# A change to a kernel

A Trainium2 kernel in Tile. Each change is traced through the code before it is run; then its result is given, and at the end why.

## The inputs

From the reference program:

~~~python
D_MODEL = 1024
BATCH = 1
SEQ = 256
DEPTH = 2
GRID_W = 64
CTX_LEN = 256
EPS = 1e-6
NEG_INF = -1e30
CHUNK = 128
SGU_GROUPS = 4
SGU_CH = 128
SGU_WIDTH = SGU_GROUPS * SGU_CH
HEAD_DIM = 64
N_Q_HEADS = 8
N_KV_HEADS = 2
Q_PER_KV = N_Q_HEADS // N_KV_HEADS
ATTN_WIDTH = N_Q_HEADS * HEAD_DIM
KV_WIDTH = N_KV_HEADS * HEAD_DIM
WINDOW = 128
ATTN_BLOCK = 128
ATTN_SCALE = HEAD_DIM ** -0.5
ROPE_BASE = 10000.0
ROPE_FREQS = HEAD_DIM // 4
EVEN_SPLITS = (SGU_WIDTH, 2 * SGU_WIDTH, 2 * SGU_WIDTH + ATTN_WIDTH, 2 * SGU_WIDTH + ATTN_WIDTH + KV_WIDTH)
IN_EVEN = 2 * SGU_WIDTH + ATTN_WIDTH + 2 * KV_WIDTH
MIX_EVEN = SGU_WIDTH + ATTN_WIDTH
D_RNN = 1280
LRU_BLOCKS = 10
LRU_BLOCK = D_RNN // LRU_BLOCKS
CONV_W = 4
CONV_LEFT = 2
LRU_C = 8.0
D_FF = 2816
N_EXPERTS = 8
TOP_K = 2
N_EVEN = (DEPTH + 1) // 2
N_ODD = DEPTH // 2
kernel_name = "hybrid_sgu_swa_rglru_moe_dit_block"
~~~

The reference program's inputs, by name, type and shape:

~~~text
x: float32 [1, 256, 1024]
c: float32 [1, 1024]
ctx: float32 [1, 256, 1024]
c_ctx: float32 [1024]
ada_w_e: float32 [1, 1024, 6144]
ada_b_e: float32 [1, 6144]
norm1_e: float32 [1, 1024]
norm2_e: float32 [1, 1024]
w_in_e: float32 [1, 1024, 1792]
sgu_w: float32 [1, 4, 128, 128]
sgu_b: float32 [1, 4, 128]
attn_sink: float32 [1, 8]
w_out_e: float32 [1, 1024, 1024]
ffn_w1: float32 [1, 1024, 2816]
ffn_w3: float32 [1, 1024, 2816]
ffn_w2: float32 [1, 2816, 1024]
ada_w_o: float32 [1, 1024, 6144]
ada_b_o: float32 [1, 6144]
norm1_o: float32 [1, 1024]
norm2_o: float32 [1, 1024]
w_in_o: float32 [1, 1024, 2560]
conv_w: float32 [1, 4, 1280]
conv_b: float32 [1, 1280]
lru_wa: float32 [1, 2, 10, 128, 128]
lru_ba: float32 [1, 2, 1280]
lru_wx: float32 [1, 2, 10, 128, 128]
lru_bx: float32 [1, 2, 1280]
lru_lambda: float32 [1, 2, 1280]
w_out_o: float32 [1, 1280, 1024]
router_w: float32 [1, 1024, 8]
moe_w1: float32 [1, 8, 1024, 2816]
moe_w3: float32 [1, 8, 1024, 2816]
moe_w2: float32 [1, 8, 2816, 1024]
final_norm: float32 [1024]
~~~

## The kernel

This version passes the check below. Parts that the changes do not touch are left out, as marked.

~~~python
import math
from contextlib import ExitStack
import numpy as np
import concourse.bass as bass
import concourse.tile as tile
from concourse import mybir
from concourse._compat import with_exitstack
from concourse.bass import ds
F32 = mybir.dt.float32
F32R = mybir.dt.float32r
I32 = mybir.dt.int32
U32 = mybir.dt.uint32
# ... lines 13 to 16 left out
P = 128
D = 1024
KT = D // P
NT = 4
# ... lines 21 to 23 left out
NB = 10
# ... lines 25 to 31 left out
C_ONE = C_LT + 128
C_SLOT = C_ONE + 128
C_E8 = C_SLOT + 128
C_TOT = C_E8 + 8
C_MASK = C_TOT
C_COS = C_MASK + 256
C_SIN = C_COS + 256
C_ID = C_SIN + 256
C_ALL = C_ID + 128
def shape_constants():
    c = np.zeros((P, C_ALL), np.float32)
    c[:, C_ID:C_ID + 128] = np.eye(P)
# ... lines 44 to 56 left out
    for p in range(P):
        dd = p % 64
        axis, half, f = dd // 32, (dd // 16) % 2, dd % 16
        ang = (pos[axis] * freqs[f]).astype(np.float32)
        c[p, C_COS:C_COS + 256] = np.cos(ang)
        c[p, C_SIN:C_SIN + 256] = np.sin(ang) * (1.0 if half else -1.0)
    c[:, C_SLOT:C_SLOT + 128] = i[None, :]
    c[:, C_E8:C_E8 + 8] = np.arange(8)
    return c
class Stream:
    def __init__(self, nc, units, slots, hslots, tag):
        self.nc, self.units, self.slots, self.hslots, self.tag = nc, units, slots, hslots, tag
        self.halves = [(i, j) for i, u in enumerate(units) if u["cut"] for j in range(2)]
# ... lines 70 to 77 stand in the diff
                return
            pool, tag = pool
            t = pool.tile([P, 2048], F32, tag=tag, name=f"raw{self.tag}{i}")
            for dst, src in self.units[i]["parts"](t):
                self.nc.sync.dma_start(dst, src)
            self.rt[i] = t
            self.n_dma += 1
    def pump(self):
        self.pump_dma()
        while self.n_split < len(self.halves):
            i, j = self.halves[self.n_split]
            pool, before = self.hslots(self.n_split)
            if i >= self.n_dma or pool is None or before is not None and before >= self.n_used:
                return
            h, l = [pool.tile([P, 1024], F32R, tag=k, name=f"{k}{self.tag}{i}{j}") for k in ("wh", "wl")]
            for hv, lv, src in self.units[i]["cut"](h, l, self.rt[i], j):
                sp = (self.nc.scalar.copy(hv, src),
                      self.nc.vector.tensor_tensor(lv, src, hv.bitcast(F32), op=ALU.subtract))
                if self.behind:
                    self.behind(*sp)
            self.hl[i, j] = (h, l)
            self.n_split += 1
            if j == 1:
                del self.rt[i]
                self.freed.add(i)
                self.pump_dma()
    def get(self, *keys, n=1, pump=True):
        self.n_used += self.cur
        self.cur = n
        if pump:
            self.pump()
        r = []
        for _ in range(n):
            i = self.n_get
            assert self.units[i]["key"] in keys, (self.units[i]["key"], keys)
            r.append(self.hl.pop((i, self.n_half)))
            self.n_half += 1
            if self.n_half == 2:
                self.n_half, self.n_get = 0, i + 1
        return r if n > 1 else r[0]
    def get_raw(self, key):
        i = self.n_get
        assert self.units[i]["key"] == key, (self.units[i]["key"], key)
# ... lines 121 to 124 left out
        return self.rt.pop(i)
    def done_raw(self):
        self.freed.add(self.n_get - 1)
# ... lines 128 to 130 left out
def by_columns(h, l, r, j):
    src = r.rearrange("p (k f) -> p k f", k=8)[:, :, 128 * j:128 * j + 128]
    return [tuple(t.rearrange("p (k f) -> p k f", k=8) for t in (h, l)) + (src,)]
def kunit(key, w, k0, nk, c0, ncol, cut=by_rows):
    def parts(t):
        dst = t[:, :nk * ncol].rearrange("p (k f) -> p k f", k=nk)
        src = w[k0 * P:(k0 + nk) * P, c0:c0 + ncol].rearrange("(k p) f -> p k f", p=P)
        return [(dst, src)]
# ... lines 139 to 141 left out
def views(hl, nk):
    return tuple(t.rearrange("p (k f) -> p k f", k=nk) for t in hl)
@with_exitstack
def tile_block(ctx, tc, a, out):
    nc = tc.nc
    V, S, T = nc.vector, nc.scalar, nc.tensor
    HALF_FF = D_FF // 256
    GW = [512] * 5 + [256]
    units = []
    we, wo = a["ada_w_e"][0], a["ada_w_o"][0]
    def ada_units(name, w, n):
        for u in range(2):
            units.append(kunit((name, n, u), w, 4 * u, 4, 512 * n, 512, None))
    def q_cut(h, l, r, j):
        src = r.rearrange("p (k a h d) -> p k a h d", k=4, a=2, h=4)[:, 2 * j:2 * j + 2]
        hv, lv = [t.rearrange("p (k h a d) -> p k h a d", k=2, h=4, a=2) for t in (h, l)]
        return [(hv[:, :, :, i], lv[:, :, :, i], src[:, :, i]) for i in range(2)]
    def woe_unit(u):
        w = a["w_out_e"][0]
        def parts(t):
            r = []
            for c in range(2):
                for i in range(2):
                    r0 = 512 + 256 * i + 64 * (2 * u + c)
                    r.append((t[64 * i:64 * i + 64, D * c:D * c + D], w[r0:r0 + 64, :]))
            return r
        return dict(key=("woe", 2 + u), parts=parts, cut=by_rows)
    def lru_unit(b):
        def parts(t):
            r = []
            for d in range(2):
                for j, w in enumerate((a["lru_wa"][0], a["lru_wx"][0])):
                    o = 256 * (2 * d + j)
                    r.append((t[:, o:o + 256].rearrange("p (h f) -> p h f", h=2),
                              w[d, 2 * b:2 * b + 2].rearrange("h p f -> p h f")))
            return r
        return dict(key=("lru", b), parts=parts, cut=None)
    def moe_p_units(e, g, w1, w3):
        r = []
        for nm, w in (("m1", w1), ("m3", w3)):
            if GW[g] == 512:
                r += [kunit((nm, e, g, u), w, 4 * u, 4, 512 * g, 512) for u in range(2)]
            else:
                r.append(kunit((nm, e, g, 0), w, 0, 8, 512 * g, 256))
        return r
    def moe_o_units(e, g, w2):
        return [kunit(("m2", e, g, u), w2, 4 * g + 2 * u, 2, 0, D) for u in range(GW[g] // 256)]
# ... lines 189 to 208 stand in the diff
            units += [cunit(("f1", g), f1, 256 * g), cunit(("f3", g), f3, 256 * g)]
            ada_units("ao", wo, AO[g])
        if g > 0:
            units.append(kunit(("f2", g - 1), f2, 2 * (g - 1), 2, 0, D))
    ada_units("ao", wo, AO[HALF_FF])
    ODD = [("gate", 0), ("gate", 1), ("rec", 0), ("gate", 2), ("lru", 0), ("rec", 1), ("rec", 2), ("lru", 1), ("gate", 3), ("rec", 3), ("lru", 2), ("rec", 4), ("lru", 3), ("gate", 4), ("lru", 4)]
    for k, b in ODD:
        units.append(lru_unit(b) if k == "lru" else cunit((k, b), wio, (D_RNN if k == "rec" else 0) + 256 * b))
    WHOLE = 3
    units += [kunit(("woo", b), a["w_out_o"][0], 2 * b, 2, 0, D, by_rows if b >= WHOLE else None)
              for b in range(NB // 2)]
    n_dense = len(units)
    steps = [(e, g) for e in range(NE) for g in range(6)]
    for k in range(len(steps) + 1):
        if k < len(steps):
            e, g = steps[k]
            units += moe_p_units(e, g, m1[e], m3[e])
        if k > 0:
            e, g = steps[k - 1]
            units += moe_o_units(e, g, m2[e])
# ... lines 229 to 231 left out
    cp = ctx.enter_context(tc.tile_pool(name="const", bufs=1))
    small = ctx.enter_context(tc.tile_pool(name="small", bufs=2))
    rawp = ctx.enter_context(tc.tile_pool(name="raw", bufs=NRAW))
    hlp = ctx.enter_context(tc.tile_pool(name="hl", bufs=HA))
    pp = ctx.enter_context(tc.tile_pool(name="ps", bufs=1, space=PSUM))
    ctr = [0]
    def nm(s):
        ctr[0] += 1
        return f"{s}_{ctr[0]}"
    def bank(tag, bufs):
        return pp.tile([P, 512], F32, tag=tag, bufs=bufs, name=nm(tag))
    def mm():
        return bank("mm", 4)
    def tr():
        return bank("tr", 2)
# ... lines 247 to 250 left out
    def mm3(dst, aH, aL, bH, bL, start, stop):
        T.matmul(dst, aH, bH, start=start, stop=False)
        T.matmul(dst, aH, bL, start=False, stop=False)
        return T.matmul(dst, aL, bH, start=False, stop=stop)
    rawB, hlB = [], []
    def slots(i):
# ... lines 257 to 260 left out
        before = i - NRAW_MOE if m >= NRAW_MOE else None
# ... lines 262 to 265 left out
        return (lp, "xn"), before
    h_dense = 2 * sum(u["cut"] is not None for u in units[:n_dense])
# ... lines 268 to 278 left out
    st = Stream(nc, units, slots, hslots, "")
    CT = cp.tile([P, C_TOT], F32, name="CT")
    ident = cp.tile([P, P], F32, name="ident")
    VT = cp.tile([P, 3, P], F32, name="VT")
    AB = cp.tile([P, 2, 2, 2, KT], F32, name="AB")
    Xl = cp.tile([P, 2, D], F32, name="Xl")
    gates = {}
    gates["ao", 5, 0] = cp.tile([P, D], F32, name="gate_o5")
    rwA = cp.tile([P, KT, NE], F32, name="rwA")
    lgB, cnt_p = [cp.tile([P, NE], F32, name=k) for k in ("lgB", "cntp")]
    G, M, M1, M2, pos, lg, mx, mf = [cp.tile([P, 2, NE], F32, name=k)
                                     for k in ("G", "M", "M1", "M2", "pos", "lg", "mxr", "mfr")]
# ... lines 291 to 296 stand in the diff
        return lp.tile(shape, dt, tag=tag, name=nm(tag))
    esA = ctx.enter_context(ExitStack())
    cpA = esA.enter_context(tc.tile_pool(name="constA", bufs=1))
    gates["ao", 2, 0] = cpA.tile([P, D], F32, name="gate_o2")
    rw = cpA.tile([P, KT, NE], F32, name="rw")
    esG = esA.enter_context(ExitStack())
    gpE = esG.enter_context(tc.tile_pool(name="gateE", bufs=1))
    Xc = gpE.tile([P, 2, D], F32, name="Xc")
    act = cpA.tile([P, KT, 32], F32, name="act")
    def xt(t):
        return Xl[:, t, :] if t < 2 else Xc[:, t - 2, :]
    def ada_mm(name, n):
        p = po()
        for u in range(2):
            w = st.get_raw((name, n, u)).rearrange("p (k f) -> p k f", k=4)
            for g in range(4):
                T.matmul(p[32 * g:32 * g + 32, :], act[:, 4 * u + g, :], w[:, g, :],
                         start=(u == 0), stop=(u == 1))
            st.done_raw()
        s = gpE.tile([P, 512], F32, tag="adas", bufs=2, name=nm("adas"))
        V.tensor_copy(s, p)
        return s
    def ada_fin(name, n, s, streams=(0, 1)):
        layer = 0 if name == "ae" else 1
        sec, half = n // 2, n % 2
        if sec in (2, 5):
            sl = slice(512 * half, 512 * half + 512)
            for s_ in streams:
                g = gates[name, sec, s_]
                p = tr()
                T.matmul(p, CT[:, C_SELB + 128 * s_:C_SELB + 128 * s_ + 128], s, start=True, stop=True)
                V.tensor_tensor(g[:, sl], p, g[:, sl], op=ALU.add)
            return
        p = tr()
        for j in range(4):
            T.matmul(p[:, 2 * j:2 * j + 2], s[:, 128 * j:128 * j + 128], CT[:, C_SEL2:C_SEL2 + 2],
                     start=True, stop=True)
        which, c0 = sec // 3, 4 * half
        bias = VT[:, layer, 8 * sec + c0:8 * sec + c0 + 4]
        pv = p[:, 0:8].rearrange("p (j s) -> p s j", s=2)
        for s_ in range(2):
            if sec % 3 == 0:
                V.tensor_tensor(AB[:, which, s_, 1, c0:c0 + 4], pv[:, s_], bias, op=ALU.add)
            else:
                t = small.tile([P, 4], F32, tag="adat", name=nm("adat"))
                V.tensor_tensor(t, pv[:, s_], bias, op=ALU.add)
                nrm = VT[:, layer, 48 + 8 * which + c0:48 + 8 * which + c0 + 4]
                V.scalar_tensor_tensor(AB[:, which, s_, 0, c0:c0 + 4], t, 1.0, nrm, op0=ALU.add, op1=ALU.mult)
    def gate_init(name, sec, streams, after):
        ab = a["ada_b_e" if name == "ae" else "ada_b_o"]
        for s_ in streams:
            if (name, sec, s_) not in gates:
                gates[name, sec, s_] = gpE.tile([P, D], F32, tag="gate", bufs=4, name=nm("gate"))
            g = gates[name, sec, s_]
            V.tensor_copy(g[:, 0:1], after)
            nc.scalar.dma_start(g, bcast_row(ab[0, sec * D:(sec + 1) * D], D))
    def rstd_of(ss, n, scale, tag):
        v, q, r, t = [small.tile([P, n], F32, tag=tag + c, name=nm(tag + c)) for c in "vqrt"]
        V.tensor_scalar(v, ss, scale, EPS, op0=ALU.mult, op1=ALU.add)
        root = S.activation(q, v, AF.Sqrt)
        V.reciprocal(r, q)
        V.tensor_tensor(t, v, r, op=ALU.mult)
        V.tensor_tensor(t, t, r, op=ALU.mult)
        V.tensor_scalar(t, t, -0.5, 1.5, op0=ALU.mult, op1=ALU.add)
        V.tensor_tensor(r, r, t, op=ALU.mult)
        rstd_of.root = root
        return r
    def stat(t, ss, junk):
        S.activation(junk, xt(t), AF.Square, accum_out=ss[:, t:t + 1])
    def new_ss():
        return small.tile([P, NT], F32, tag="ss", name=nm("ss"))
    def scale_rows(s_, ss, xn):
        r = rstd_of(ss[:, 2 * s_:2 * s_ + 2], 2, 1.0 / D, "nr")
        for i in range(2):
            V.tensor_scalar(xn[:, i, :], xt(2 * s_ + i), r[:, i:i + 1], None, op0=ALU.mult)
    def mod_T(xn, s_, which, c2, t):
        p = tr()
        for j in range(2):
            for i in range(2):
                c = 2 * c2 + j
                T.transpose(p[:, 256 * j + 128 * i:256 * j + 128 * i + 128], xn[:, i, c * P:c * P + P], ident)
        for j in range(2):
            c = 2 * c2 + j
            S.activation(t[:, j], p[:, 256 * j:256 * j + 256], AF.Identity,
# ... lines 381 to 386 stand in the diff
            for c2 in range(KT // 2):
                t = ht().rearrange("p (j f) -> p j f", j=2)
                mod_T(xn, s_, which, c2, t)
                cs = slice(256 * s_, 256 * s_ + 256)
                hs = hH[:, 2 * c2:2 * c2 + 2, cs]
                V.tensor_copy(hs, t)
                V.tensor_tensor(hL[:, 2 * c2:2 * c2 + 2, cs], t, hs.bitcast(F32), op=ALU.subtract)
    def h_tiles():
        return big("hH", [P, KT, 512], F32R), big("hL", [P, KT, 512], F32R)
    def ws_pair(key, hH, hL, evac, n=512, apart=False):
        def prod(w, p, ts):
            wH, wL = views(w, 8)
            for k in range(KT):
                mm3(p[:, ts], wH[:, k, :], wL[:, k, :], hH[:, k, ts], hL[:, k, ts], k == 0, k == KT - 1)
        if apart:
            w, p = st.get(key, n=2), [mm(), mm()]
            for s_ in range(2):
                for j in range(2):
                    prod(w[j], p[j], slice(256 * s_, 256 * s_ + 256))
# ... lines 406 to 408 left out
        for j in range(2):
            w, p = st.get(key), mm()
            prod(w, p, slice(0, n))
            evac(j, p)
    def resid(name, sec, t, half, p):
        sl = slice(512 * half, 512 * half + 512)
        tmp = cpA.tile([P, 512], F32, tag="rtmp", bufs=2, name=nm("rtmp"))
        V.tensor_tensor(tmp, p, gates[name, sec, t // 2][:, sl], op=ALU.mult)
        return V.tensor_tensor(xt(t)[:, sl], xt(t)[:, sl], tmp, op=ALU.add)
    def router():
        def ab_cols(k):
            return AB[:, 1, 0, k, :, None].to_broadcast([P, KT, NE])
        V.tensor_tensor(rwA, rw, ab_cols(0), op=ALU.mult)
        V.tensor_tensor(rw, rw, ab_cols(1), op=ALU.mult)
        p = po()
        for k in range(KT):
# ... lines 425 to 452 stand in the diff
            load_rows(50, 2, a["lru_ba"][0].rearrange("d (r f) -> (d r) f", f=P))
# ... lines 454 to 488 stand in the diff
            if pend:
# ... lines 490 to 495 stand in the diff
            sw = sp.tile([P, 4, P], F32, name="sw")
            nc.scalar.dma_start(sw, a["sgu_w"][0].rearrange("g p q -> p g q"))
            sb = sp.tile([P, 4, P], F32, name="sb")
            nc.scalar.dma_start(sb.rearrange("p g q -> p (g q)"), bcast_row(a["sgu_b"][0], 512))
            sk = sp.tile([P, 8], F32, name="sk")
# ... lines 501 to 535 stand in the diff
                    bs = small.tile([P, 6], F32, tag="bs", name=nm("bs"))
                    V.bn_stats(bs, vg[:, t, P * g:P * g + P])
                    V.bn_aggr(mv[:, 4 * t + g, :], bs)
            rs = rstd_of(mv[:, :, 1], 16, 1.0, "sg")
            for t in range(NT):
                for g in range(4):
                    j = 4 * t + g
                    V.tensor_scalar(vg[:, t, P * g:P * g + P], vg[:, t, P * g:P * g + P], mv[:, j, 0:1],
                                    rs[:, j:j + 1], op0=ALU.subtract, op1=ALU.mult)
            def rope(dst, p):
                sh = sp.tile([P, 256], F32, tag="rsh", bufs=2, name=nm("rsh"))
                V.stream_shuffle(sh, p[:, 0:256], SWAP16)
                V.tensor_tensor(dst[:, 0:256], p[:, 0:256], cos, op=ALU.mult)
                V.tensor_tensor(sh, sh, sin, op=ALU.mult)
                V.tensor_tensor(dst[:, 0:256], dst[:, 0:256], sh, op=ALU.add)
                S.copy(dst[:, 256:512], p[:, 256:512])
            kT = sp.tile([P, 512], F32, name="kT")
            vT = sp.tile([P, 512], F32, tag="pt", bufs=5, name="vT")
            def ev(j, p):
                if j == 0:
                    rope(kT, p)
# ... lines 557 to 563 stand in the diff
                wH, wL = views(st.get(("q", u // 2)), 2)
                for c in range(4):
                    cs = slice(P * c, P * c + P)
                    for k in range(2):
# ... lines 568 to 574 stand in the diff
                T.transpose(p[:, P * t:P * t + P], vT[:, P * t:P * t + P], ident)
            V.tensor_copy(vv, p.rearrange("p (t f) -> p t f", t=NT))
            swT = sp.tile([P, 4, P], F32, name="swT")
            p = tr()
            for g in range(4):
                T.transpose(p[:, P * g:P * g + P], sw[:, g, :], ident)
            S.copy(swT, p.rearrange("p (t f) -> p t f", t=4))
            for c in range(4):
                rope(qT[:, c], pq[c])
            xH, xL = hH, hL
            def sgu(g):
                p = po()
                for t in range(NT):
                    T.matmul(p[:, P * t:P * t + P], vg[:, t, P * g:P * g + P], swT[:, g, :], start=True, stop=True)
                m = ht().rearrange("p (t f) -> p t f", t=NT)
                V.tensor_tensor(m, p.rearrange("p (t f) -> p t f", t=NT),
                                sb[:, g, None, :].to_broadcast([P, NT, P]), op=ALU.add)
                mf = m.rearrange("p t f -> p (t f)")
                V.tensor_tensor(mf, mf, uT[:, g, :], op=ALU.mult)
                V.tensor_copy(xH[:, g, :], mf)
                V.tensor_tensor(xL[:, g, :], mf, xH[:, g, :].bitcast(F32), op=ALU.subtract)
            combos = [(c, i, t) for c in range(4) for i in range(2) for t in range(NT)]
            sc_t, pr_t, pt_t, ob = {}, {}, {}, {}
            def scores(j):
                c, i, t = combos[j]
                rw = slice(64 * i, 64 * i + 64)
                k0 = 0 if t < 2 else 256
                n = 512 - k0
                p = mm()
                T.matmul(p[:, :n], qT[rw, c, P * t:P * t + P], kT[rw, k0:512], start=True, stop=(t >= 2))
                if t < 2:
                    off = P - P * t
                    T.matmul(p[:, off:off + P], ident, CE[:, P * t:P * t + P],
                             start=False, stop=True)
                sc_t[j] = p
            def soft(j):
# ... lines 611 to 613 left out
                p = sc_t.pop(j)
                mx = small.tile([P, 4], F32, tag="mx", bufs=4, name=nm("mx"))
                V.tensor_reduce(mx[:, 0:1], p[:, :n], axis=AX.X, op=ALU.max)
                V.tensor_scalar(mx[:, 1:2], mx[:, 0:1], -0.125, nsk[:, h:h + 1], op0=ALU.mult, op1=ALU.min)
                pr = sp.tile([P, 512], F32, tag="pt", bufs=5, name=nm("pr"))
                S.activation(mx[:, 3:4], sk[:, h:h + 1], AF.Exp, bias=mx[:, 1:2], scale=1.0)
                S.activation(pr[:, :n], p[:, :n], AF.Exp, bias=mx[:, 1:2], scale=0.125, accum_out=mx[:, 2:3])
                V.tensor_tensor(mx[:, 2:3], mx[:, 2:3], mx[:, 3:4], op=ALU.add)
                V.reciprocal(mx[:, 2:3], mx[:, 2:3])
                V.tensor_scalar(pr[:, :n], pr[:, :n], mx[:, 2:3], None, op0=ALU.mult)
                pr_t[j] = pr
            def ptrans(j):
                nb = 4 if combos[j][2] < 2 else 2
                pr = pr_t.pop(j)
                p = tr()
                for b in range(nb):
                    T.transpose(p[:, P * b:P * b + P], pr[:, P * b:P * b + P], ident)
                pt = sp.tile([P, 512], F32, tag="pt", bufs=5, name=nm("pt"))
                S.copy(pt[:, :P * nb], p[:, :P * nb])
                pt_t[j] = pt
            def av(j):
                c, i, t = combos[j]
                pt = pt_t.pop(j)
# ... lines 637 to 640 left out
                for jj, b in enumerate(blocks):
                    T.matmul(ob[c][64 * i:64 * i + 64, P * t:P * t + P], vv[:, b, 64 * i:64 * i + 64],
                             pt[:, P * jj:P * jj + P], start=(jj == 0), stop=(jj == nb - 1))
                if i == 1 and t == NT - 1:
                    o = ob.pop(c)
                    S.copy(xH[:, 4 + c, :], o)
                    V.tensor_tensor(xL[:, 4 + c, :], o, xH[:, 4 + c, :].bitcast(F32), op=ALU.subtract)
# ... lines 648 to 659 left out
            order = [(t, h) for t in range(NT) for h in range(2)]
            def woe(k, t, h, w):
                tk, cs = slice(P * t, P * t + P), slice(512 * h, 512 * h + 512)
                mm3(accs[t, h], xH[:, k, tk], xL[:, k, tk], w[0][:, cs], w[1][:, cs], k == 0, k == KT - 1)
            for k in range(KT - 2):
                w = st.get(("woe", k // 2))
                for (t, h) in order:
                    if k == 0:
                        accs[t, h] = tr() if t == 0 else po() if t == 1 else mm()
                    woe(k, t, h, w)
            w = st.get(("woe", 3), n=2)
            ss = new_ss()
            for (t, h) in order:
                for k in range(2):
                    woe(KT - 2 + k, t, h, w[k])
                with tc.high_priority():
                    resid("ae", 2, t, h, accs[t, h])
                    if h == 1:
# ... lines 678 to 683 stand in the diff
            acc = sp.tile([P, NT, D], F32, name="facc")
            gs = {}
            def ffn_p(g):
                gH = sp.tile([P, 2, 512], F32R, tag="gH", bufs=2, name=nm("gH"))
                gL = sp.tile([P, 2, 512], F32R, tag="gL", bufs=2, name=nm("gL"))
                gs[g] = gH, gL
                s1 = {}
                def ev1(j, p):
                    s1[j] = sp.tile([P, 512], F32, tag="s1", bufs=3, name=nm("s1"))
                    S.activation(s1[j], p, AF.Silu)
                def ev3(j, p):
                    V.tensor_tensor(s1[j], s1[j], p, op=ALU.mult)
                    S.copy(gH[:, j, :], s1[j])
                    V.tensor_tensor(gL[:, j, :], s1[j], gH[:, j, :].bitcast(F32), op=ALU.subtract)
                ws_pair(("f1", g), hH, hL, ev1, apart=g == 0)
                ws_pair(("f3", g), hH, hL, ev3)
            def ffn_o(g):
                w = st.get(("f2", g), n=2)
                gH, gL = gs.pop(g)
                for t in range(NT):
                    for h in range(2):
                        tk, cs = slice(P * t, P * t + P), slice(512 * h, 512 * h + 512)
                        p = po()
                        for k in range(2):
                            mm3(p, gH[:, k, tk], gL[:, k, tk], w[k][0][:, cs], w[k][1][:, cs], k == 0, k == 1)
                        if g == 0:
                            S.copy(acc[:, t, cs], p)
                        else:
                            V.tensor_tensor(acc[:, t, cs], p, acc[:, t, cs], op=ALU.add)
            for g in range(HALF_FF):
                ffn_p(g)
                s_ = ada_mm("ao", AO[g])
                if 0 < g < HALF_FF - 1:
                    ffn_o(g - 1)
                ada_fin("ao", AO[g], s_, (0,))
                if AO[g] == 9:
                    router()
                if g == HALF_FF - 2:
                    for t in range(NT):
                        V.tensor_tensor(acc[:, t, :], acc[:, t, :], gates["ae", 5, t // 2], op=ALU.mult)
                        V.tensor_tensor(xt(t), xt(t), acc[:, t, :], op=ALU.add)
            ss = new_ss()
            w = st.get(("f2", HALF_FF - 2), ("f2", HALF_FF - 1), n=4)
            gl = [gs.pop(HALF_FF - 2), gs.pop(HALF_FF - 1)]
            for t in range(NT):
                for h in range(2):
                    tk, cs = slice(P * t, P * t + P), slice(512 * h, 512 * h + 512)
                    p = po()
                    for k in range(4):
                        gH, gL = gl[k // 2]
                        mm3(p, gH[:, k % 2, tk], gL[:, k % 2, tk], w[k][0][:, cs], w[k][1][:, cs], k == 0, k == 3)
                    with tc.high_priority():
                        resid("ae", 5, t, h, p)
                        if h == 1:
                            stat(t, ss, acc[:, t, :])
                if t % 2 == 1:
                    norm_s(0, t // 2, ss, acc[:, t - 1:t + 1, :], hH, hL)
            s_ = ada_mm("ao", AO[HALF_FF])
            ada_fin("ao", AO[HALF_FF], s_, (0,))
        esG.close()
        with tc.tile_pool(name="odd", bufs=1) as sp:
            gT = sp.tile([P, NB, 256], F32, name="gT")
            hs = sp.tile([P, NB, 256], F32, name="hs")
            def col(i):
                return VT[:, 2, i:i + 1]
            def gate(b):
                def ev_gate(j, p):
                    if b < 3:
                        S.activation(gT[:, 2 * b + j, :], p[:, :256], AF.Gelu_apprx_tanh)
                    else:
                        S.copy(gT[:, 2 * b + j, :], p[:, :256])
                ws_pair(("gate", b), hH, hL, ev_gate, n=256)
            tfs = {}
            def rec(b):
                def ev_rec(j, p):
                    blk = 2 * b + j
                    pv = p.rearrange("p (s f) -> p s f", s=2)
                    tf = sp.tile([P, 2, 256], F32, tag="tf", bufs=4, name=nm("tf"))
                    S.activation(tf, pv, AF.Identity, scale=col(20 + blk), bias=col(40 + blk))
                    for i, o in ((0, -2), (1, -1), (3, 1)):
                        lo, hi = max(0, -o), 256 - max(0, o)
                        V.scalar_tensor_tensor(tf[:, :, lo:hi], pv[:, :, lo + o:hi + o], col(10 * i + blk),
                                               tf[:, :, lo:hi], op0=ALU.mult, op1=ALU.add)
                    tfs[b, j] = tf.rearrange("p s f -> p (s f)")
                ws_pair(("rec", b), hH, hL, ev_rec)
# ... lines 769 to 772 left out
            def halves(k):
                return [sp.tile([P, 2, 512], F32, tag="rz", bufs=10, name=nm(k)) for _ in range(2)]
            def lru_gates(b):
                w = st.get_raw(("lru", b))[:, :1024].rearrange("p (d w h f) -> p d w h f", d=2, w=2, h=2)
                if b % 2 == 0:
                    t = big("xn", [P, 4, 512], F32)
# ... lines 779 to 782 left out
                for j in range(2):
                    for d in range(2):
                        for x in range(2):
                            p = (mm if j == 0 else tr if d == 0 else po)()
                            T.matmul(p, w[:, d, x, j, :], tfs[b, j], start=True, stop=True)
                            dst = (R, I)[x][j][:, d, :]
                            S.activation(dst, p, AF.Sigmoid, bias=col(50 + 20 * x + 10 * d + 2 * b + j))
                            if x == 1:
                                V.tensor_tensor(dst, dst, tfs[b, j], op=ALU.mult)
                st.done_raw()
                Z = halves("Z")
                for j in range(2):
                    for d in range(2):
                        last = S.activation(Z[j][:, d, :], R[j][:, d, :], AF.Tanh, scale=c20(sp8, b, j, d))
                parts[b] = R, I, Z
                return last
            def lru_decay(b):
                R, I, Z = parts[b]
                for j in range(2):
                    for d in range(2):
                        A_ = R[j][:, d, :]
                        last = S.activation(A_, A_, AF.Exp, scale=c20(nsp8, b, j, d))
                    for d in range(2):
                        sq = ht()
                        V.tensor_tensor(sq, R[j][:, d], R[j][:, d], op=ALU.mult)
                        V.scalar_tensor_tensor(Z[j][:, d], sq, 1.0, Z[j][:, d], op0=ALU.add, op1=ALU.mult)
# ... lines 809 to 837 left out
            for b in range(NB // 2):
# ... lines 839 to 856 left out
                if b < NB // 2 - 1:
                    for k in range(2):
                        wH, wL = st.get(("woo", b))
                        for t in range(2):
                            for h in range(2):
                                tk, cs = slice(P * t, P * t + P), slice(512 * h, 512 * h + 512)
# ... lines 863 to 868 left out
            for t in range(2):
                for h in range(2):
                    tk, cs = slice(P * t, P * t + P), slice(512 * h, 512 * h + 512)
# ... lines 872 to 874 left out
            with tc.issue_after(last_g.ins):
                S.activation(small.tile([P, 1], F32, tag="warm", name="warm"), CT[:, C_ONE:C_ONE + 1], AF.Sqrt)
            rr, sqs = {}, {}
            for t in range(2):
                sqs[t] = sq = small.tile([P, 2], F32, tag="sq", name=nm("sq"))
                for h in range(2):
                    cs, tk = slice(512 * h, 512 * h + 512), slice(P * t, P * t + P)
# ... lines 882 to 903 left out
        hlB.append(ctx.enter_context(tc.tile_pool(name="hlB", bufs=HB - HA)))
        moe = ctx.enter_context(tc.tile_pool(name="moe", bufs=1))
        rawB.append(ctx.enter_context(tc.tile_pool(name="rawB", bufs=NRAW_B)))
# ... lines 907 to 955 left out
        def gather(dst_key, dsp, n):
# ... lines 957 to 959 left out
            for c2 in range(KT // 2):
                p = tr() if dst_key or c2 < 2 else po()
                for j in range(2):
                    cs = slice(P * (2 * c2 + j), P * (2 * c2 + j) + P)
# ... lines 964 to 968 left out
                for j in range(2):
                    c = 2 * c2 + j
                    x = S.activation(tm[:, j], p[:, 256 * j:256 * j + n], AF.Identity,
                                     scale=AB[:, 1, 0, 0, c:c + 1], bias=AB[:, 1, 0, 1, c:c + 1])
# ... lines 973 to 987 left out
        def moe_p(s_, e, g, x, c0):
# ... lines 989 to 992 left out
            for name, p in (("m1", p1), ("m3", p3)):
                for u in range(8 // nk):
                    wH, wL = views(s_.get((name, e, g, u // 2)), nk)
# ... lines 996 to 1013 left out
        def moe_o(s_, e, g, key):
# ... lines 1015 to 1017 left out
            for k in range(GW[g] // P):
                wH, wL = s_.get(("m2", e, g, k // 2))
                js = slice(P * k, P * k + P)
                for h in range(2):
                    cs = slice(512 * h, 512 * h + 512)
# ... lines 1023 to 1065 left out
        st.behind = behind(last_h, last_l)
# ... lines 1067 to 1069 left out
        st.behind = behind(*done[1])
# ... lines 1071 to 1123 left out
    with ExitStack():
        fn = moe.tile([P, D], F32, tag="xTH", name="fn")
        nc.sync.dma_start(fn, bcast_row(a["final_norm"], D))
        for t in range(2):
# ... lines 1128 to 1132 left out
            for h in range(2):
                cs = slice(512 * h, 512 * h + 512)
# ... lines 1135 to 1155 left out
~~~

## The check

Each version is built for the chip and then run in the instruction-level simulator with its race detector on. The run must end, and the outputs must be finite and agree with the reference within bounds. A version can fail by a data race, a semaphore race, a deadlock, NaN or inf, wrong values, a read of memory that it has not written, or a refusal by the build. The simulator fills memory that was never written with NaN and refuses most reads of bytes that still belong to an earlier tile. Tile gives a tile its slot at its first write; tiles of one tag take their slots in the order in which the code first writes them, while other ready work may be reordered; a deadlock over slots is found when the kernel is built.

## Change 1, to the kernel above

~~~diff
--- before.py
+++ after.py
@@ -70,8 +70,8 @@
         self.n_dma = self.n_split = self.n_used = self.n_get = self.n_half = self.cur = 0
         self.rt, self.hl, self.freed = {}, {}, set()
         self.behind = None
-    def pump_dma(self):
-        while self.n_dma < len(self.units):
+    def pump_dma(self, n=None):
+        while self.n_dma < (n or len(self.units)):
             i = self.n_dma
             pool, before = self.slots(i)
             if pool is None or before is not None and before not in self.freed:
@@ -189,20 +189,21 @@
     win, wio = a["w_in_e"][0], a["w_in_o"][0]
     f1, f3, f2 = a["ffn_w1"][0], a["ffn_w3"][0], a["ffn_w2"][0]
     m1, m3, m2 = a["moe_w1"][0], a["moe_w3"][0], a["moe_w2"][0]
-    for n in range(4):
-        ada_units("ae", we, n)
     e1_units = [kunit(("v", u), win, 4 * u, 4, 512, 512) for u in range(2)]
     e1_units += [cunit(("u", u), win, 256 * u) for u in range(2)]
     e1_units.append(cunit("kv", win, 1536))
     e1_units += [kunit(("q", u), win, 4 * u, 4, 1024, 512, q_cut) for u in range(2)]
     e1_units.append(kunit(("woe", 0), a["w_out_e"][0], 0, 2, 0, D))
+    for n in (0, 2):
+        ada_units("ae", we, n)
     for i, un in enumerate(e1_units):
         units.append(un)
-        if i < 7:
-            ada_units("ae", we, 4 + i)
+        for n in ((1, 3), (4,), (5,), (6,), (7,), (8,), (9,), ())[i]:
+            ada_units("ae", we, n)
     units.append(kunit(("woe", 1), a["w_out_e"][0], 2, 2, 0, D))
     units += [woe_unit(u) for u in range(2)]
-    ada_units("ae", we, 11)
+    for n in (10, 11):
+        ada_units("ae", we, n)
     AO = list(range(12))
     for g in range(HALF_FF + 1):
         if g < HALF_FF:
@@ -291,6 +292,7 @@
     mi = cp.tile([P, 2, NE], U32, name="mir")
     ovf = cp.tile([P, 3, 2, 3], F32, name="ovf")
     ovi = cp.tile([P, 8], I32, name="ovi")
+    sp8, nsp8 = [cp.tile([P, 20], F32, name=f"lam{i}") for i in range(2)]
     e8 = CT[:, C_E8:C_E8 + 8]
     lp = ctx.enter_context(tc.tile_pool(name="long", bufs=1))
     def big(tag, shape, dt):
@@ -381,6 +383,28 @@
                          scale=AB[:, which, s_, 0, c:c + 1], bias=AB[:, which, s_, 1, c:c + 1])
     def ht():
         return lp.tile([P, 512], F32, tag="ht", bufs=2, name=nm("ht"))
+    def turn_rows(s_, ss, xn):
+        scale_rows(s_, ss, xn)
+        for c2 in range(KT // 2):
+            p = mm()
+            for j in range(2):
+                for i in range(2):
+                    c = 2 * c2 + j
+                    T.transpose(p[:, 256 * j + 128 * i:256 * j + 128 * i + 128], xn[:, i, c * P:c * P + P], ident)
+            for j in range(2):
+                c = 2 * c2 + j
+                S.copy(xn[:, :, c * P:c * P + P], p[:, 256 * j:256 * j + 256].rearrange("p (i f) -> p i f", i=2))
+    def mod_turned(which, s_, c2, xn, hH, hL):
+        t = ht().rearrange("p (j i f) -> p j i f", j=2, i=2)
+        for j in range(2):
+            c = 2 * c2 + j
+            S.activation(t[:, j], xn[:, :, c * P:c * P + P], AF.Identity,
+                         scale=AB[:, which, s_, 0, c:c + 1], bias=AB[:, which, s_, 1, c:c + 1])
+        cs = slice(256 * s_, 256 * s_ + 256)
+        t = t.rearrange("p j i f -> p j (i f)")
+        hs = hH[:, 2 * c2:2 * c2 + 2, cs]
+        V.tensor_copy(hs, t)
+        V.tensor_tensor(hL[:, 2 * c2:2 * c2 + 2, cs], t, hs.bitcast(F32), op=ALU.subtract)
     def norm_s(which, s_, ss, xn, hH, hL):
         with tc.high_priority():
             scale_rows(s_, ss, xn)
@@ -425,28 +449,35 @@
             T.matmul(p[:, :NE], CT[:, C_ONE:C_ONE + 128], rw[:, k, :], start=(k == 0), stop=(k == KT - 1))
         V.tensor_copy(lgB, p[:, :NE])
     with ExitStack():
-        with tc.tile_pool(name="rows", bufs=1) as sp:
-            nc.scalar.dma_start(ident, a["shape_consts"][:, C_ID:C_ALL])
-            crow = sp.tile([16, P], F32, name="crow")
-            nc.scalar.dma_start(crow[0:8, :], a["c"][0].rearrange("(r f) -> r f", f=P))
-            nc.scalar.dma_start(crow[8:16, :], a["c_ctx"].rearrange("(r f) -> r f", f=P))
-            st.pump_dma()
-            for s_, k in enumerate(("x", "ctx")):
-                for i in range(2):
-                    nc.sync.dma_start(xt(2 * s_ + i), a[k][0, P * i:P * i + P, :])
-            nc.scalar.dma_start(CT, a["shape_consts"][:, 0:C_TOT])
-            p = tr()
-            T.transpose(p[:, 0:16], crow, ident[0:16, 0:16])
-            V.memset(act, 0.0)
-            S.activation(act[:, :, 0:2], p[:, 0:16].rearrange("p (s k) -> p k s", s=2), AF.Silu)
-            rows = sp.tile([P, 3, P], F32, name="rows")
-            V.memset(rows, 0.0)
-            def load_rows(r0, l, src):
-                nc.scalar.dma_start(rows[r0:r0 + src.shape[0], l, :], src)
-            for l, (b, n1, n2) in enumerate((("ada_b_e", "norm1_e", "norm2_e"), ("ada_b_o", "norm1_o", "norm2_o"))):
-                load_rows(0, l, a[b][0].rearrange("(r f) -> r f", f=P))
-                load_rows(48, l, a[n1][0].rearrange("(r f) -> r f", f=P))
-                load_rows(56, l, a[n2][0].rearrange("(r f) -> r f", f=P))
+        rows = cpA.tile([P, 3, P], F32, name="rows")
+        crow = ht()[0:16, 0:P]
+        nc.scalar.dma_start(ident, a["shape_consts"][:, C_ID:C_ALL])
+        nc.scalar.dma_start(crow[0:8, :], a["c"][0].rearrange("(r f) -> r f", f=P))
+        nc.scalar.dma_start(crow[8:16, :], a["c_ctx"].rearrange("(r f) -> r f", f=P))
+        st.pump_dma(2)
+        for i in range(2):
+            nc.sync.dma_start(xt(i), a["x"][0, P * i:P * i + P, :])
+        st.pump_dma()
+        for i in range(2):
+            nc.sync.dma_start(xt(2 + i), a["ctx"][0, P * i:P * i + P, :])
+        V.memset(rows, 0.0)
+        def load_rows(r0, l, src):
+            nc.scalar.dma_start(rows[r0:r0 + src.shape[0], l, :], src)
+        def load_mod(l, b, n1, n2):
+            load_rows(0, l, a[b][0].rearrange("(r f) -> r f", f=P))
+            load_rows(48, l, a[n1][0].rearrange("(r f) -> r f", f=P))
+            load_rows(56, l, a[n2][0].rearrange("(r f) -> r f", f=P))
+        load_mod(0, "ada_b_e", "norm1_e", "norm2_e")
+        nc.scalar.dma_start(CT, a["shape_consts"][:, 0:C_TOT])
+        p = tr()
+        T.transpose(p[:, 0:16], crow, ident[0:16, 0:16])
+        V.memset(act, 0.0)
+        S.activation(act[:, :, 0:2], p[:, 0:16].rearrange("p (s k) -> p k s", s=2), AF.Silu)
+        p = tr()
+        T.transpose(p[:, 0:P], rows[:, 0, :], ident)
+        V.tensor_copy(VT[:, 0], p[:, 0:P])
+        def late_rows():
+            load_mod(1, "ada_b_o", "norm1_o", "norm2_o")
             nc.scalar.dma_start(rw, a["router_w"][0].rearrange("(k p) e -> p k e", p=P))
             load_rows(0, 2, a["conv_w"][0].rearrange("j (r f) -> (j r) f", f=P))
             load_rows(40, 2, a["conv_b"][0].rearrange("(r f) -> r f", f=P))
@@ -454,35 +485,27 @@
             load_rows(70, 2, a["lru_bx"][0].rearrange("d (r f) -> (d r) f", f=P))
             load_rows(90, 2, a["lru_lambda"][0].rearrange("d (r f) -> (d r) f", f=P))
             p = tr()
-            for l in range(3):
+            for l in range(1, 3):
                 T.transpose(p[:, P * l:P * l + P], rows[:, l, :], ident)
-            V.tensor_copy(VT, p[:, :3 * P].rearrange("p (l f) -> p l f", l=3))
-        lam = VT[:, 2, 90:110]
-        sp8, nsp8 = [cp.tile([P, 20], F32, name=f"lam{i}") for i in range(2)]
-        e_, s_, q_ = [small.tile([P, 20], F32, tag=f"lamt{i}", bufs=1, name=f"lamt{i}") for i in range(3)]
-        V.tensor_scalar(e_, lam, -1.0, None, op0=ALU.mult)
-        V.tensor_tensor(e_, e_, lam, op=ALU.min)
-        S.activation(e_, e_, AF.Exp)
-        V.tensor_scalar(s_, e_, 2.0, None, op0=ALU.add)
-        V.reciprocal(s_, s_)
-        V.tensor_tensor(s_, s_, e_, op=ALU.mult)
-        V.tensor_tensor(q_, s_, s_, op=ALU.mult)
-        V.tensor_scalar(sp8, q_, 1.0 / 17, 1.0 / 15, op0=ALU.mult, op1=ALU.add)
-        for i in (13, 11, 9, 7, 5, 3, 1):
-            V.tensor_tensor(sp8, sp8, q_, op=ALU.mult)
-            V.tensor_scalar(sp8, sp8, 1.0 / i, None, op0=ALU.add)
-        V.tensor_tensor(sp8, sp8, s_, op=ALU.mult)
-        V.tensor_scalar(e_, lam, -1.0, 0.0, op0=ALU.mult, op1=ALU.max)
-        V.scalar_tensor_tensor(sp8, sp8, 2.0, e_, op0=ALU.mult, op1=ALU.add)
-        V.tensor_scalar(sp8, sp8, 8.0, None, op0=ALU.mult)
-        V.tensor_scalar(nsp8, sp8, -1.0, None, op0=ALU.mult)
-        pend = None
-        for n in range(4):
-            s = ada_mm("ae", n)
-            if pend:
-                ada_fin(*pend)
-            pend = ("ae", n, s)
-        ada_fin(*pend)
+            V.tensor_copy(VT[:, 1:], p[:, P:3 * P].rearrange("p (l f) -> p l f", l=2))
+            lam = VT[:, 2, 90:110]
+            e_, s_, q_ = [small.tile([P, 20], F32, tag=f"lamt{i}", bufs=1, name=f"lamt{i}") for i in range(3)]
+            V.tensor_scalar(e_, lam, -1.0, None, op0=ALU.mult)
+            V.tensor_tensor(e_, e_, lam, op=ALU.min)
+            S.activation(e_, e_, AF.Exp)
+            V.tensor_scalar(s_, e_, 2.0, None, op0=ALU.add)
+            V.reciprocal(s_, s_)
+            V.tensor_tensor(s_, s_, e_, op=ALU.mult)
+            V.tensor_tensor(q_, s_, s_, op=ALU.mult)
+            V.tensor_scalar(sp8, q_, 1.0 / 17, 1.0 / 15, op0=ALU.mult, op1=ALU.add)
+            for i in (13, 11, 9, 7, 5, 3, 1):
+                V.tensor_tensor(sp8, sp8, q_, op=ALU.mult)
+                V.tensor_scalar(sp8, sp8, 1.0 / i, None, op0=ALU.add)
+            V.tensor_tensor(sp8, sp8, s_, op=ALU.mult)
+            V.tensor_scalar(e_, lam, -1.0, 0.0, op0=ALU.mult, op1=ALU.max)
+            V.scalar_tensor_tensor(sp8, sp8, 2.0, e_, op0=ALU.mult, op1=ALU.add)
+            V.tensor_scalar(sp8, sp8, 8.0, None, op0=ALU.mult)
+            V.tensor_scalar(nsp8, sp8, -1.0, None, op0=ALU.mult)
         pend = []
         def ada_step(n):
             s = ada_mm("ae", n)
@@ -490,6 +513,32 @@
                 ada_fin(*pend.pop())
             pend.append(("ae", n, s))
         with tc.tile_pool(name="e1", bufs=1) as sp:
+            vg = sp.tile([P, NT, 512], F32, name="vg")
+            uT = sp.tile([P, 4, 512], F32, name="uT")
+            xns = [t.rearrange("p a f -> p (a f)").rearrange("p (i f) -> p i f", i=2) for t in (vg, uT)]
+            ss = new_ss()
+            for t in range(NT):
+                stat(t, ss, xns[t // 2][:, t % 2, :])
+            for s_ in range(2):
+                turn_rows(s_, ss, xns[s_])
+            late_rows()
+            hH, hL = h_tiles()
+            pv = [mm() for _ in range(NT)]
+            for u in range(4):
+                if u % 2 == 0:
+                    for n in (u // 2, 2 + u // 2):
+                        ada_step(n)
+                    ada_fin(*pend.pop())
+                    for c2 in range(u, u + 2):
+                        for s_ in range(2):
+                            mod_turned(0, s_, c2, xns[s_], hH, hL)
+                wH, wL = views(st.get(("v", u // 2)), 2)
+                for t in range(NT):
+                    tk = slice(P * t, P * t + P)
+                    for k in range(2):
+                        mm3(pv[t], hH[:, 2 * u + k, tk], hL[:, 2 * u + k, tk], wH[:, k, :], wL[:, k, :],
+                            u == 0 and k == 0, u == 3 and k == 1)
+            ada_step(4)
             CE = sp.tile([P, C_ID - C_TOT], F32, name="CE")
             nc.scalar.dma_start(CE, a["shape_consts"][:, C_TOT:C_ID])
             cos, sin = CE[:, C_COS - C_TOT:C_COS - C_TOT + 256], CE[:, C_SIN - C_TOT:C_SIN - C_TOT + 256]
@@ -501,35 +550,16 @@
             nc.scalar.dma_start(sk, bcast_row(a["attn_sink"][0], 8))
             nsk = sp.tile([P, 8], F32, name="nsk")
             V.tensor_scalar(nsk, sk, -1.0, None, op0=ALU.mult)
-            vg = sp.tile([P, NT, 512], F32, name="vg")
-            uT = sp.tile([P, 4, 512], F32, name="uT")
-            xns = [t.rearrange("p a f -> p (a f)").rearrange("p (i f) -> p i f", i=2) for t in (vg, uT)]
-            ss = new_ss()
-            for t in range(NT):
-                stat(t, ss, xns[t // 2][:, t % 2, :])
-            hH, hL = h_tiles()
-            for s_ in range(2):
-                norm_s(0, s_, ss, xns[s_], hH, hL)
             for sec in (2, 5):
                 gate_init("ae", sec, (0, 1), hH[:, 0, 0:1].bitcast(F32))
                 gate_init("ao", sec, (0,), hH[:, 0, 0:1].bitcast(F32))
-            pv = [mm() for _ in range(NT)]
-            for u in range(4):
-                wH, wL = views(st.get(("v", u // 2)), 2)
-                for t in range(NT):
-                    tk = slice(P * t, P * t + P)
-                    for k in range(2):
-                        mm3(pv[t], hH[:, 2 * u + k, tk], hL[:, 2 * u + k, tk], wH[:, k, :], wL[:, k, :],
-                            u == 0 and k == 0, u == 3 and k == 1)
-                if u % 2 == 1:
-                    ada_step(4 + u // 2)
             for t in range(NT):
                 S.activation(vg[:, t, :], pv[t], AF.Gelu_apprx_tanh)
             for u in range(2):
                 def ev(j, p, u=u):
                     S.activation(uT[:, 2 * u + j, :], p, AF.Gelu_apprx_tanh)
                 ws_pair(("u", u), hH, hL, ev)
-                ada_step(6 + u)
+                ada_step(5 + u)
             mv = sp.tile([P, 16, 2], F32, name="mv")
             for t in range(NT):
                 for g in range(4):
@@ -557,7 +587,7 @@
                 else:
                     S.copy(vT, p)
             ws_pair("kv", hH, hL, ev)
-            ada_step(8)
+            ada_step(7)
             qT = big("xn", [P, 4, 512], F32)
             pq = [mm() for _ in range(4)]
             for u in range(4):
@@ -568,7 +598,8 @@
                         mm3(pq[c], wH[:, k, cs], wL[:, k, cs], hH[:, 2 * u + k, :], hL[:, 2 * u + k, :],
                             u == 0 and k == 0, u == 3 and k == 1)
                 if u % 2 == 1:
-                    ada_step(9 + u // 2)
+                    ada_step(8 + u // 2)
+            ada_fin(*pend.pop())
             vv = sp.tile([P, NT, P], F32, name="vv")
             p = tr()
             for t in range(NT):
@@ -678,6 +709,7 @@
                         stat(t, ss, xns[t // 2][:, t % 2, :])
                 if h == 1 and t % 2 == 1:
                     norm_s(1, t // 2, ss, xns[t // 2], hH, hL)
+            ada_step(10)
             ada_step(11)
             ada_fin(*pend.pop())
         with tc.tile_pool(name="ffn", bufs=1) as sp:
~~~

### Trace

1. The diff, hunk by hunk.
 - `pump_dma` gains a bound `n`.
 - The unit list is reordered: ae 0, 2, v0, ae 1, 3, v1, ae 4, and so on, with ae 10, 11 after woe.
 - `sp8, nsp8` move up in pool `cp`.
 - `turn_rows` and `mod_turned` are added (tags `mm`, `ht`, tiles `xn`, `hH`, `hL`).
 - The set-up block loses pool `rows`: `rows` goes to `cpA` and `crow` into an `ht` tile. `VT` is filled in two parts, and layers 1, 2, `rw` and the lambda series go to `late_rows`.
 - `e1` normalises first and modulates between ada steps. The gate, CE and sw loads follow.
 - The ada step numbers shift by one. An `ada_fin` is added after q, and `ada_step(10)` is added before 11.

2. Does `pump_dma(2)` lose units? `while self.n_dma < (n or len(self.units))` loads units 0 and 1; the next bare call starts at 2. `n_dma` persists, so nothing is loaded twice. x rows go between the calls and ctx rows after. At this point nothing is in `freed`, so a `before` simply returns and the sync queue is not blocked.

3. Does consumption match the list? `e1_units` holds v0, v1, u0, u1, kv, q0, q1, woe0: eight, and the tuple of tuples has eight entries. The list is ae0, ae2, v0, ae1, ae3, v1, ae4, u0, ae5, u1, ae6, kv, ae7, q0, ae8, q1, ae9, woe0, woe1, woe2, woe3, ae10, ae11. The code at u=0 runs `for n in (u // 2, 2 + u // 2)`, that is 0, 2, then gets v0 twice (u=0, 1). At u=2 it runs 1, 3, then v1 twice. Then 4; u0, 5; u1, 6; kv, 7; q0, 8 (q loop u=1); q1, 9 (u=3); the woe units; 10, 11. Every key assertion holds.

4. Can a raw unit be missing when asked for? The units are consumed strictly in order. When unit i is wanted, everything before it is freed, either by `done_raw` or by the split that its `get` needed, and a finished split calls `pump_dma`. Four adas in a row occurred before (eight at the start). The total count, `n_dense` and the number of cut halves are unchanged. Part of `get_raw` and `done_raw` is left out; the printed parts show no index that depends on the old order.

5. The `pend` chain. `ada_step(0)` pushes 0; `ada_step(2)` finishes 0 and pushes 2; `ada_fin(*pend.pop())` finishes 2. So sections 0 and 1, half 0, are ready: AB columns `c0:c0+4` = 0..3. Then c2 = 0, 1 read c = 0..3. At u=2, n = 1 and 3 fill columns 4..7, and c2 = 2, 3 read them. The v matmuls at u=0, 1 use hH chunks 0..3 and at u=2, 3 chunks 4..7. Each chunk has its writer first.

6. Are gates initialised before their add? `ada_step(4)` finds `pend` empty and only pushes. `gate_init` follows, and `ada_step(5)` finishes 4, the first user of `gates["ae", 2, s_]`. 5 finishes at step 6, well before `resid("ae", 2, ...)`. Then 6..9 give sections 3 and 4; the new `ada_fin` after q completes 9 before `norm_s(1, ...)`. 10 finishes in step 11 and 11 right after, before the FFN reads `gates["ae", 5, ...]`. The `adas` tag has two buffers, with at most one pending plus one new.

7. Is the in-place turn sound? `scale_rows` fills `xn[:, i, :]` with 1024 columns. For c2 = 0 the four transposes read chunks 0 and 1 of rows 0, 1 into one bank at columns 0, 128, 256, 384. The copies then put `p[:, 256 * j:...]`, as [P, 2, 128], over the same two chunks. No later transpose reads an overwritten chunk: c2 = 3 reads chunks 6, 7 only. Tile orders the write after the transposes that read those bytes. The result has features on partitions and token 128*i+f at `xn[:, i, c*P+f]`.

8. `mod_turned`: t is [P, 2, 2, 128], and `t[:, j]` matches `xn[:, :, c*P:c*P+P]`. Scale and bias are [P, 1] columns for chunk c, which now lies on partitions. Regrouped as [P, 2, 256], t matches `hs`. These are ScalarE reads of PSUM and SBUF and VectorE work in SBUF, all legal. The rounding to F32R and the subtraction equal those of the old path.

9. Buffer lifetimes. `xns` alias `vg` and `uT`. The first writes are the `stat` junk outputs, so no unwritten bytes are read. The last `mod_turned` reads come at u=2; the Gelu writes to `vg` and `uT` come afterwards in program order, on the same tile objects, so write-after-read is tracked. Eight `mm` tiles from `turn_rows` are first written before the four `pv` tiles and are released by their copies. While `pv` holds all four `mm` banks, ada steps use `po` and `tr` only, so no cycle arises.

10. `crow` in an `ht` tile: rows 0..7 and 8..15 are both loaded over 128 columns before the [16, 128] transpose reads them. Its handle is not used after that. The next `ht` writers take the other slot and then this one, after the transpose; no reader of `crow` stands behind them.

11. `rows` and `VT`. The memset covers all three layers. Layer 0 gets rows 0..47, 48..55, 56..63, and its transpose writes all 128 columns of `VT[:, 0]`. `ada_fin` for "ae" reads layer 0 only. `late_rows` loads layer 1 and layer 2 rows 0..109 and transposes l = 1, 2 into `p[:, P:3*P]`, exactly the range copied to `VT[:, 1:]`. `lam` reads columns 90..109 of layer 2, the lambda rows. `sp8` is fully written by its first `tensor_scalar`. The names `e_, s_, q_` are local, so the outer `s_` loops are unharmed. `rw` arrives before `router`.

12. Does the scalar queue hang in `late_rows`? Its DMAs into `rows` wait for the memset on V. The transposes wait for the DMAs, V for the transposes, and `S.activation(e_, e_, AF.Exp)` for V. Every edge points back to something issued earlier. CT is loaded before `ada_fin` reads `C_SEL2`, and `ident` before the first transpose. CE, sb, sk and sw are loaded after v but before rope, sgu and soft.

13. Late ada steps: `ada_step(10)` takes `po` after `accs[1, h]` was read by `resid`; `tr` likewise after `accs[0, h]`. PSUM tags and bank counts are unchanged, and the Trainium skill puts one matmul output within one 2 KiB bank, which the [P, 512] F32 ada tile fills exactly.

14. Space: `rows` now stays through `e1`, `ffn` and `odd`, adding 3*128*4 = 1536 bytes per partition; `crow` no longer needs its own. NRAW and HA are left out, so the total cannot be formed.

15. Weighing. No index, order or lifetime failed. The riskiest new access is the in-place copy in `turn_rows` over `xn[:, :, c*P:c*P+P]`, closed by each transpose group reading only the two chunks it later overwrites. Next is the split gating of AB, closed by the `ada_fin(*pend.pop())` before `mod_turned`. The remaining doubt is the extra 1536 bytes and the omitted Stream lines. The forecast is a pass.

Verdict before the run: it passes the check (chance of passing: 84 in 100).

### Result

The version passed the check.

## Why change 1 passed

A near version read memory that it had not written, or went out of bounds:

~~~text
RuntimeError: Attempt to read data for sbuf tensor AB_73 (id: 9) accessed memory that's uninitialized
~~~

From that version to this one:

~~~diff
--- before.py
+++ after.py
@@ -600,4 +600,5 @@
                 if u % 2 == 1:
                     ada_step(8 + u // 2)
+            ada_fin(*pend.pop())
             vv = sp.tile([P, NT, P], F32, name="vv")
             p = tr()
~~~

The place that could most easily break is the hand-over from `ada_step(9)` to `norm_s(1, ...)`. `ada_step(n)` only pushes section n and finishes the one already waiting. The q loop now ends with `ada_step(8 + u // 2)`, so 9 is left in `pend`. The old loop ended with step 10, which finished 9.

For n = 9, `sec, half = n // 2, n % 2` gives 4 and 1. `ada_fin` therefore writes the scales `AB[:, 1, s_, 0, 4:8]`. `norm_s(1, t // 2, ...)` reads them as `scale=AB[:, which, s_, 0, c:c + 1]` for c = 4 to 7. The next step, `ada_step(10)`, comes after both of those calls. The added `ada_fin(*pend.pop())` writes the four columns per stream first.

The near version differs by that line alone, and its message names `AB` as uninitialized. The message does not name the instruction; likely it is the first activation at c = 4 in the second norm. The rule comes from the check and the message: a version can fail by a read of memory that it has not written. The write's place comes from the code.

The trace in hindsight. The forecast was right. Step 6 decided it: "the new `ada_fin` after q completes 9 before `norm_s(1, ...)`". The recount agrees: 6 and 7 are section 3, 8 and 9 section 4, and 10 is finished inside `ada_step(11)`. Step 15 ranks the in-place copy first and, for `AB`, names only the pop before `mod_turned`; the near run shows that the later pop carries its own risk. Step 4 rests partly on left-out lines of `Stream`, and step 14 formed no total because `NRAW` and `HA` are not printed. The pass settles for this build that 1536 more bytes fit and that the unit order works; it settles nothing about a chip.

To carry over. When a change renumbers steps that finish their work one call late, check which item is still pending before each consumer, and which columns only that item writes.
